# A change to a kernel

A Trainium2 kernel in raw Bass. Each change is traced through the code before it is run; then its result is given, and at the end why.

## The inputs

From the reference program:

~~~python
D_MODEL = 1024
BATCH = 1
SEQ = 512
DEPTH = 1
EPS = 1e-6
HG_HEADS = 8
HG_DK = 128
HG_DV = D_MODEL // HG_HEADS
HG_KW = HG_HEADS * HG_DK
HG_VW = HG_HEADS * HG_DV
HG_CHUNK = 32
CONV_WIDTH = D_MODEL
CONV_K = 31
IN_SIZES = (HG_KW, HG_KW, HG_VW, HG_VW, CONV_WIDTH, CONV_WIDTH, D_MODEL, D_MODEL)
IN_SPLITS = tuple(int(s) for s in np.cumsum(IN_SIZES)[:-1])
N_IN = sum(IN_SIZES)
PEER_HEADS = 8
PEER_NKEYS = 128
PEER_EXPERTS = PEER_NKEYS * PEER_NKEYS
PEER_DQ = 256
PEER_TOPK = 16
PEER_BLOCK = 128
DEPTH_2 = 2
N_MIXERS = 3
HEAD_DIM = 64
BLOCK = 128
D_FF = 4 * D_MODEL
A_HEADS = D_MODEL // HEAD_DIM
A_GROUPS = ((128, 1, 6), (512, 4, 5), (2048, 16, 5))
B_HEADS = D_MODEL // (2 * HEAD_DIM)
C_HEADS = D_MODEL // HEAD_DIM
C_KV_HEADS = 4
C_GROUP = C_HEADS // C_KV_HEADS
GRID_W = 64
ROPE_THETA = 10000.0
AXIS_ROPE_DIM = HEAD_DIM // 2
NUM_BUCKETS = 32
REL_MAX_DISTANCE = 1024
REL_BIAS_HEADS = A_HEADS
_drawn_inputs = setup_inputs
def setup_inputs(seed=0):
    out = dict(first_inputs(seed))
    for name, value in second_inputs(seed + 1).items():
        if name != "x":
            out[name + "_2"] = value
    return out
def setup_inputs(seed=0):
    import zlib
    import numpy as np
    out = dict(_drawn_inputs(seed))
    spreads = {}
    factors = {'ada_b': 2.876,
     'norm1_g': 6.731,
     'hg_norm_g': 8.0,
     'conv_b': 7.927,
     'conv_ln_g': 8.0,
     'conv_ln_b': 8.0,
     'norm2_g': 6.133,
     'norm_mix_g_2': 4.848,
     'norm_final_g_2': 8.237,
     'b_lambda_2': 4.903,
     'b_subln_g_2': 46.441,
     'norm_mlp_g_2': 3.424}
    for name, (base, spread) in spreads.items():
        noise = np.random.default_rng([zlib.crc32(name.encode()), seed]).standard_normal(out[name].shape)
        drawn = base * np.exp(spread * noise) if base else spread * noise
        out[name] = jnp.asarray(drawn.astype(out[name].dtype))
    for name, factor in factors.items():
        out[name] = (out[name] * factor).astype(out[name].dtype)
    return out
~~~

## The kernel

This version passes the check below. Parts that the changes do not touch are left out, as marked.

~~~python
from contextlib import ExitStack, contextmanager
import numpy as np
import concourse.bass as bass
from concourse import mybir
from concourse.alu_op_type import AluOpType as ALU
P = 128
T = 512
D = 1024
KT = D // P
TT = T // P
EPS = 1e-6
HEADS = 8
CONV_K = 31
LEVELS = (64, 32, 16, 8, 4, 2, 1)
PEER_HEADS, NKEYS, TOPK = 8, 128, 16
SLOTS = PEER_HEADS * TOPK
A_HEADS = 16
# ... lines 18 to 25 left out
RING = 4
BANKS = 4
# ... lines 28 to 43 left out
class Steps:
    def __init__(self, eng, sem):
        self.eng, self.sem, self.count, self.regs = eng, sem, 0, []
# ... lines 47 to 51 left out
    def mark(self, ins):
        ins.then_inc(self.sem, 1)
        self.count += 1
    def wait(self):
        self.eng.wait_ge(self.sem, self.value())
    def done(self, ins):
        self.mark(ins)
        self.wait()
    @contextmanager
    def loop(self, n, per):
        at = self.count
        with self.eng.Fori(0, n) as i:
            self.regs.append((i, per))
            yield i
            self.regs.pop()
        assert self.count - at == per, (self.count - at, per)
        self.count = at + n * per
def build(nc, panels, xT, cols, consts, lmask, keysT, oh, rel, blam, outT, gdram, adram, btab, strips_dram):
    F32 = mybir.dt.float32
    U32 = mybir.dt.uint32
    ACT = mybir.ActivationFunctionType
    AX = mybir.AxisListType
    v_, s_, g_, t_ = nc.vector, nc.scalar, nc.gpsimd, nc.tensor
    ctx = ExitStack()
    with ctx:
        def sb(name, shape, dt=F32):
            return ctx.enter_context(nc.sbuf_tensor(name, shape, dt))
        F32R = mybir.dt.float32r
        def both(name, shape):
            with nc.sbuf_tensor(name, shape, F32) as t:
                pass
            return t, ctx.enter_context(nc.sbuf_tensor(name + "_r", shape, F32R))
        def sem(name):
            return ctx.enter_context(nc.semaphore(name))
        ps = ctx.enter_context(nc.psum_tensor("ps", [P, 8, 512], F32))
        hT = sb("hT", [P, KT, T])
        BF16 = mybir.dt.bfloat16
        uT, uT_r = both("uT", [P, KT, T])
# ... lines 90 to 96 stand in the diff
        ones = sb("ones", [P, P])
        act_out = sb("act_out", [P, 1, T])
        rbs = sb("rbs", [35, 16])
        ada = sb("ada", [P, 48])
        small = sb("small", [P, 96])
        with nc.sbuf_tensor("arena", [P, 27520], F32) as arena:
            pass
# ... lines 104 to 110 stand in the diff
            a = arena[:, at:at + n]
            if len(shape) == 1:
                return a
            names = "abcd"[:len(shape)]
            return a.rearrange("p (" + " ".join(names) + ") -> p " + " ".join(names),
                               **{names[k]: shape[k] for k in range(1, len(shape))})
        og, cv, sga, sgb = (view(4096 * n, KT, T) for n in range(4))
        og_r, cv_r, sga_r = parts[:3]
        at = 4096
        ohs = arena[0:35, 20000:22048].rearrange("p (a b) -> p a b", a=2)
        gtab = arena[0:16, 23000:25048].rearrange("p (a b) -> p a b", a=2)
        lm = arena[:, 18944:19968].bitcast(U32).rearrange("p (a b) -> p a b", a=8)
        osc = view(25100, T)
        ulo = part_x
        cvh = part_x
        lam = view(25700, 4, 64)
        lamt = view(25956, 64)
        qb = view(at, 2, T)
        kb = view(at + 1024, 2, T)
        vb = view(at + 2048, 2, TT, P)
        gb = view(at + 3072, 2, T)
        eb = view(at + 4096, T)
        fb = view(at + 4608, T)
        lf = view(at + 5120, T)
        bb = view(at + 5632, T)
        eq = view(at + 6144, T)
        ek = view(at + 6656, T)
        qoff = view(at + 7168, 4, P)
        koff = view(at + 7680, 4, P)
        db = view(at + 8192, 2, T)
        sd = view(at + 9216, 2, TT, P)
        soff = view(at + 10240, 2, 6, P)
        ob = view(at + 11776, T)
        osq = view(at + 12288, T)
        sg = view(16384, 2, T)
        glu = view(16384 + 1024, T + 32)
        mu = view(16384 + 2048, T)
        qpeer = view(0, 16, T)
        gbuf = view(8192, NKEYS, P)
# ... lines 150 to 156 stand in the diff
        cand = view(24576, 2048)
        oneh = cand
        tops = sb("tops", [P, PEER_HEADS, TOPK])
# ... lines 160 to 169 stand in the diff
        qT, kT = (view(4096 * n, KT, T) for n in range(2))
        qT_r = parts[0]
        vtok = view(8192, TT, D)
        pb = view(12288, 2, 2, TT, T)
        strip = view(20480, 2, STRIP)
        pt = view(22272, 2, TT, T)
        qs = sq[:, 3:5, :]
# ... lines 177 to 183 stand in the diff
        rz = sb("rz", [P, 2, TT])
        mx = sb("mx", [P, 2, TT])
        zt = sb("zt", [P, 2, TT])
        lbt = sb("lbt", [P, 24])
        lamc = sb("lamc", [P, 4])
        subc = sb("subc", [P, 1])
        alb = view(12288, 3, T)
        w_slot = [sem(f"w_slot{i}") for i in range(RING)]
        hi_ready, lo_ready = sem("hi_ready"), sem("lo_ready")
        gemm_done = sem("gemm_done")
        bank_free = [sem(f"bank_free{i}") for i in range(BANKS)]
        x_in, c_in, in_ready = sem("x_in"), sem("c_in"), sem("in_ready")
        dve_step, ones_set = sem("dve_step"), sem("ones_set")
        sq_ready, u_ready = sem("sq_ready"), sem("u_ready")
        stat_done, rs_ms, rs_sqrt = sem("stat_done"), sem("rs_ms"), sem("rs_sqrt")
        silu_c = sem("silu_c")
        strips_out = sem("strips_out")
        tab_done, tab_sb, tab_dram = sem("tab_done"), sem("tab_sb"), sem("tab_dram")
        lb_sem = sem("lb_sem")
        f_ready, lf_ready, b_ready, ek_ready = sem("f_ready"), sem("lf_ready"), sem("b_ready"), sem("ek_ready")
        off_ready, off_done, soff_ready = sem("off_ready"), sem("off_done"), sem("soff_ready")
        d_ready, e_ready, x_ready = sem("d_ready"), sem("e_ready"), sem("x_ready")
        lvl_done, lvl_evac, v_free = sem("lvl_done"), sem("lvl_evac"), sem("v_free")
        o_copied, osq_ready, og_ready = sem("o_copied"), sem("osq_ready"), sem("og_ready")
        cv_ready, mean_done, xc_ready, cvn_ready, cvs_ready = (sem(n) for n in (
            "cv_ready", "mean_done", "xc_ready", "cvn_ready", "cvs_ready"))
# ... lines 210 to 217 stand in the diff
        a_in = [sem(f"a_in{i}") for i in range(4)]
        vt_done, vt_sb = sem("vt_done"), sem("vt_sb")
        g_in = [sem(f"g_in{i}") for i in range(2)]
        hid_ready = [sem(f"hid_ready{i}") for i in range(3)]
        strip_in = [[sem(f"strip_in{s}{i}") for i in range(2)] for s in range(2)]
        att = []
        for s in range(2):
            att.append({n: sem(f"{n}_{s}") for n in (
                "staged", "lg_done", "nm_ready", "p_ready", "pn_ready", "tr_done", "pt_ready", "av_done",
                "o_ready", "oT_ready", "lse")})
        al_ready, alb_done, alb_sb = sem("al_ready"), sem("alb_done"), sem("alb_sb")
        bsq_ready = sem("bsq_ready")
        out_done, carried = sem("out_done"), sem("carried")
        block = ctx.enter_context(nc.Block())
        def col(name, k=0):
            return cc[:, COLS[name] + k:COLS[name] + k + 1]
        @block.sync
        def _(sp):
            for j in range(RING):
                sp.dma_start(ring[:, j], panels[j]).then_inc(w_slot[j], 16)
            with sp.Fori(0, 8 * Q_END // RING - 1) as i:
                for j in range(RING):
                    sp.wait_ge(gemm_done, i * RING + (j + 1))
                    sp.dma_start(ring[:, j], panels[i * RING + (RING + j)]).then_inc(w_slot[j], 16)
            sp.wait_ge(u_ready, 72)
            sp.dma_start(outT, sq[:]).then_inc(out_done, 16)
            sp.wait_ge(out_done, 16)
        @block.tensor
        def _(pe):
            not_split = [8 * Q_HEADS]
            def start_panel(q8, j, split, unit=8):
                if unit == 4:
                    pe.wait_ge(lo_ready, q8 * 4 + (j + 1 - not_split[0]))
                    pe.wait_ge(bank_free[j], q8 * 1 + 0)
                    return
                if split:
# ... lines 254 to 258 left out
            def panel(q8, j, x, n=T, unit=8, ready=None):
# ... lines 260 to 262 left out
                for k in range(KT):
                    if ready:
                        pe.wait_ge(ready[0], ready[1] + k + 1)
                    if split:
                        wh, wl = (w[:, j % RING, k, :] for w in (high_w, ring_r))
                        xh, xl = (part[:, k, :] for part in x)
                        t_.matmul(out, wh, xh, start=(k == 0), stop=False)
                        t_.matmul(out, wh, xl, start=False, stop=False)
                        last = t_.matmul(out, wl, xh, start=False, stop=(k == KT - 1))
                    else:
                        last = t_.matmul(out, ring[:, j % RING, k, :], x[:, k, 0:n], start=(k == 0), stop=(k == KT - 1))
                last.then_inc(gemm_done, 1)
            def panel_tok(q8, j, x):
                start_panel(q8, j, True)
                for tt in range(TT):
                    out = ps[:, j % BANKS, tt * P:(tt + 1) * P]
                    for k in range(KT):
                        wh, wl = (w[:, j % RING, k, :] for w in (high_w, ring_r))
                        xh, xl = (part[:, k, tt * P:(tt + 1) * P] for part in x)
                        t_.matmul(out, xh, wh, start=(k == 0), stop=False)
                        t_.matmul(out, xl, wh, start=False, stop=False)
                        last = t_.matmul(out, xh, wl, start=False, stop=(k == KT - 1))
                last.then_inc(gemm_done, 1)
            def stat(idx, tiles, ready, at):
                if idx:
                    pe.wait_ge(rs_ms, idx)
                for k, tile in enumerate(tiles):
                    pe.wait_ge(ready, at + k + 1)
                    last = t_.matmul(ps[:, 4, :], ones[:], tile, start=(k == 0), stop=(k == len(tiles) - 1))
                last.then_inc(stat_done, 1)
            def normed(r):
                return u_ready, KT * (r + (1 if r else 0))
            def square_sum(r, k):
# ... lines 296 to 298 left out
                ins = t_.matmul(ps[:, 4, :], ones[:], sq[:, k, :], start=(k == 0), stop=(k == KT - 1))
                if k == KT - 1:
                    ins.then_inc(stat_done, 1)
# ... lines 302 to 308 left out
            for tab in range(2):
                for half in range(2):
                    last = t_.matmul(ps[0:16, 4 + 2 * tab + half, :], rbs[:], ohs[:, tab, half * 512:half * 512 + 512],
                                     start=True, stop=True)
            last.then_inc(tab_done, 1)
# ... lines 314 to 317 left out
            cvec = small[:, 0:8].unsqueeze(2)
# ... lines 319 to 321 left out
            def head_off(h):
# ... lines 323 to 325 left out
                t_.matmul(ps[:, 5, 0:P], koff[:, 0, :], qoff[:, 0, :], start=True, stop=True)
                t_.matmul(ps[:, 5, P:2 * P], koff[:, 2, :], qoff[:, 3, :], start=True, stop=True).then_inc(off_done, 1)
                t_.matmul(ps[:, 6, 0:2 * P], koff[:, 3, :], qoff[:, 1:3, :], start=True, stop=True)
                t_.matmul(ps[:, 6, 2 * P:4 * P], koff[:, 1, :], qoff[:, 1:3, :], start=True, stop=True).then_inc(off_done, 1)
            def head_level(h, hh, n):
# ... lines 331 to 337 left out
                for tt in range(TT):
                    if n < 7:
                        a = b = sq[:, n, tt * P:(tt + 1) * P]
                    else:
                        a, b = kb[:, hh, tt * P:(tt + 1) * P], qb[:, hh, tt * P:(tt + 1) * P]
                    last = t_.matmul(ps[:, bank, tt * P:(tt + 1) * P], a, b, start=True, stop=True)
                last.then_inc(lvl_done, 1)
            PAIRS = {(0, 1): 0, (2, 3): 1, (0, 2): 2, (0, 3): 3, (1, 2): 4, (1, 3): 5}
            def head_pv(h, hh):
                pe.wait_ge(soff_ready, h * 2 + 2)
                pe.wait_ge(lvl_evac, h * 8 + 9)
                for j in range(TT):
                    for i in range(j + 1):
                        S = sd[:, hh, j, :] if i == j else soff[:, hh, PAIRS[i, j], :]
                        last = t_.matmul(ps[:, 6, j * P:(j + 1) * P], vb[:, hh, i, :], S, start=(i == 0), stop=(i == j))
                last.then_inc(v_free, 1)
            def head_stat(h):
                pe.wait_ge(rs_ms, h * 1 + RS_HEAD)
                pe.wait_ge(osq_ready, h * 1 + 1)
                t_.matmul(ps[:, 4, :], ones[:], osq[:], start=True, stop=True).then_inc(stat_done, 1)
# ... lines 358 to 383 left out
            with pe.Fori(0, HEADS // 2 - 1) as i:
# ... lines 385 to 407 left out
            with pe.Fori(0, KT - 1) as i:
                for j in range(4, 8):
                    gates_panel(i + Q_GATES, j)
                for j in range(4):
                    gates_panel(i + (Q_GATES + 1), j)
            for j in range(4, 8):
                gates_panel(Q_GATES + KT - 1, j)
            for k in range(KT):
                pe.wait_ge(cv_ready, k + 1)
                last = t_.matmul(ps[:, 5, :], ones[:], cv[:, k, :], start=(k == 0), stop=(k == KT - 1))
            last.then_inc(mean_done, 1)
            for j in range(KT):
                if j == 4:
                    stat(RS_LN, [sq[:, k, :] for k in range(KT)], lnsq_ready, 0)
                panel(Q_WA, j, (uT_r, og_r), ready=None if j else (in_ready, 0))
            for j in range(KT):
                panel(Q_WB, j, (cvh, cv_r), ready=None if j else (in_ready, KT))
            for j in range(KT):
                panel(Q_WOUT, j, (uT_r, sga_r), ready=None if j else (m_ready, 0))
                behind(1, j)
            norm(1)
            for j in range(16):
                panel(Q_WQ + j // 8, j % 8, (uT_r, sq_r), ready=None if j else normed(1))
            for b in range(BANKS):
                pe.wait_ge(bank_free[b], 2 * (Q_WQ + 2))
            pe.wait_ge(ky_in, 16)
            for hp in range(16):
                if hp >= 4:
                    pe.wait_ge(sc_sb, hp - 3)
                for tt in range(TT):
                    last = t_.matmul(ps[:, hp % 4, tt * P:(tt + 1) * P], qpeer[:, hp, tt * P:(tt + 1) * P], ky[:, hp, :],
                                     start=True, stop=True)
                last.then_inc(sc_done, 1)
            pe.wait_ge(sc_sb, 16)
            for tt in range(TT):
                with pe.Fori(0, 3) as i:
# ... lines 444 to 450 stand in the diff
                    for j in range(4):
                        for par in range(2):
                            n = c * 8 + (tt * 32 + 2 * j + par)
# ... lines 454 to 461 stand in the diff
                for j in range(4):
                    panel(i + (2 * Q_PEER + PER_TILE * TT), j, (uT_r, sq_r), unit=4)
            pe.wait_ge(g_evac, 130)
            def up(q, ready=None):
                for j in range(8):
                    panel(q, j, (uT_r, sq_r), ready=None if j else ready)
            def down(s, q, par, g, r=None):
                pe.wait_ge(hid_ready[s], g * 8 + 8)
                for j in range(8):
                    panel(q, j, tuple(hid[par]))
                    if r:
                        behind(r, j)
            def hidden(s, q8, groups):
                up(q8, normed(4 if s == 1 else 6))
                with pe.Fori(0, groups // 2 - 1) as i:
                    up(i * 4 + (q8 + 1))
                    down(s, i * 4 + (q8 + 2), 0, i * 2)
                    up(i * 4 + (q8 + 3))
                    down(s, i * 4 + (q8 + 4), 1, i * 2 + 1)
                e = q8 + 2 * groups - 3
                up(e)
                down(s, e + 1, 0, groups - 2)
                down(s, e + 2, 1, groups - 1, 5 if s == 1 else 7)
            q = Q_PEER + GROUPS
            down(0, q, 0, 0)
            with pe.Fori(0, GROUPS // 2 - 1) as i:
                down(0, i * 2 + (q + 1), 1, i * 2 + 1)
                down(0, i * 2 + (q + 2), 0, i * 2 + 2)
            down(0, q + GROUPS - 1, 1, GROUPS - 1, 2)
            norm(2)
            def attention(s, r, q_qkv, q_wo):
                a = att[s]
                norm(r)
                for j in range(16):
                    panel(q_qkv + j // 8, j % 8, (uT_r, sq_r), ready=None if j else normed(r))
                def token_major(j):
# ... lines 498 to 500 left out
                    for tt in range(TT):
                        last = t_.transpose(ps[:, 4 + j % 2, tt * P:(tt + 1) * P], vf[:, j % 2, tt * P:(tt + 1) * P], ident)
                    last.then_inc(vt_done, 1)
# ... lines 504 to 511 left out
                def logits(n, par, hh):
                    pe.wait_ge(a["staged"], n * 3 + 3)
                    for qt in range(TT):
                        if not (isinstance(n, int) and n * 8 + 4 * hh + qt < 4):
                            pe.wait_ge(a["nm_ready"], n * 8 + (4 * hh + qt - 3))
                        t_.matmul(ps[:, qt, :], qs[64 * hh:64 * hh + 64, par, qt * P:(qt + 1) * P],
                                  ks[64 * hh:64 * hh + 64, par, :], start=True, stop=True).then_inc(a["lg_done"], 1)
                def values(n, par, hh, u, src):
                    for qt in range(TT):
                        pe.wait_ge(a["pn_ready"], u * 4 + (qt + 1))
                        pe.wait_ge(a["pt_ready"], u * 4 + (qt + 1))
                        for kt in range(TT):
                            last = t_.transpose(ps[:, 4 + qt % 2, kt * P:(kt + 1) * P],
                                                pb[:, par, src, qt, kt * P:(kt + 1) * P], ident)
                        last.then_inc(a["tr_done"], 1)
# ... lines 527 to 529 left out
                    for kt in range(TT):
                        last = t_.matmul(ps[:, bank, :], vs[:, par, kt, :], pt[:, hh if s == 0 else par, kt, :],
                                         start=(kt == 0), stop=(kt == TT - 1))
                    last.then_inc(a["av_done"], 1)
                def bstat(u):
                    pe.wait_ge(rs_ms, u * 1 + RS_B)
                    pe.wait_ge(bsq_ready, u * 1 + 1)
                    t_.matmul(ps[:, 7, :], ones[:], sq[:, 0, :], start=True, stop=True).then_inc(stat_done, 1)
                if s == 0:
                    logits(0, 0, 0)
                    with pe.Fori(0, 3) as i:
# ... lines 541 to 556 left out
                    for g in range(3):
                        for qt in range(TT):
                            last = t_.matmul(ps[:, g, qt * P:(qt + 1) * P], wg[:, g, qt:qt + 1].to_broadcast([P, P]), ident,
                                             start=True, stop=True)
                    last.then_inc(alb_done, 1)
                else:
                    logits(0, 0, 0)
                    logits(0, 0, 1)
                    with pe.Fori(0, 3) as i:
# ... lines 566 to 592 left out
        def _(act):
# ... lines 594 to 716 left out
            with act.Fori(0, HEADS // 2 - 2) as i:
# ... lines 718 to 724 left out
            with act.Fori(0, KT) as i:
# ... lines 726 to 730 left out
                for j in range(2, 8):
                    taken(q8, j)
                    if j in (3, 5):
                        dst = sga if j == 3 else sgb
                        s_.activation(dst[:, bass.ds(i, 1), :], ps[:, j % BANKS, :], ACT.Sigmoid).then_inc(bank_free[j % BANKS], 1)
                    else:
                        s_.activation(ada[:, bass.ds(i * 4 + (16 + n), 1)], ps[:, j % BANKS, 0:1], ACT.Identity,
                                      bias=cc[:, bass.ds(i * 4 + (COLS["ada_b"] + 16 + n), 1)]).then_inc(bank_free[j % BANKS], 1)
# ... lines 739 to 770 left out
            act.dma_start(strips_dram, bass.AP(tensor=btab.tensor, offset=P - 1, ap=[[1024, 2 * A_HEADS], [-1, P], [1, STRIP]]))\
# ... lines 772 to 775 left out
            def early(b4, j):
# ... lines 777 to 783 left out
                act.dma_start(adram[bass.ds(b4 * 4 + j, 1)].rearrange("n p t -> p n t"), act_out[:])\
                   .then_inc(a_out, 16)
            with act.Fori(0, TT) as tt:
                with act.Fori(0, 2) as i:
                    for j in range(4):
                        early(tt * PER_TILE + i, j)
                early(tt * PER_TILE + 2, 0)
                early(tt * PER_TILE + 2, 1)
                act.wait_ge(gate_in, tt * 1 + 1)
                s_.activation(slot[:, 2, :], slot[:, 2, :], ACT.Exp).then_inc(gate_exp, 1)
                early(tt * PER_TILE + 2, 2)
                early(tt * PER_TILE + 2, 3)
                act.wait_ge(g_out, tt * 64 + 16)
                with act.Fori(0, 4) as c:
                    for j in range(4):
                        for par in range(2):
                            act.wait_ge(gmm_done, tt * 32 + c * 8 + (2 * j + par + 3))
                            s_.activation(gbuf[:, :, bass.ds(c * 32 + (8 * j + 4 * par), 4)].rearrange("p i t -> p t i"),
                                          ps[:, 6 + par, :].rearrange("p (a b) -> p a b", a=4), ACT.Copy).then_inc(g_evac, 1)
                        early(tt * PER_TILE + c + 3, j)
                act.wait_ge(g_evac, tt * 32 + 34)
                for c in range(4):
                    act.dma_start(gdram[bass.ds(tt, 1), 32 * c:32 * c + 32].rearrange("s i j t -> j (s i) t"),
                                  gbuf[:, 32 * c:32 * c + 32, :]).then_inc(g_out, 16)
            with act.Fori(0, GROUPS - PER_TILE * TT // 2) as i:
                for j in range(4):
                    early(i + PER_TILE * TT, j)
            def gates(g, par):
                for k in range(8):
                    act.dma_start(gi[:, par, k, :].rearrange("p (a t) -> p a t", a=TT),
                                  gdram[:, bass.ds(g * 8 + k, 1)].rearrange("a i j t -> j (i a) t")).then_inc(g_in[par], 16)
            def fetch(m8, j, first=False):
                if not first:
                    act.wait_ge(hid_ready[0], m8 * 8 + (j - 3))
                act.dma_start(gel[:, j % 4:j % 4 + 1, :], adram[bass.ds(m8 * 8 + j, 1)].rearrange("n p t -> p n t")
# ... lines 819 to 831 left out
            def hidden(s, q8, groups):
                up(s, q8, 0, 0, first=True)
                with act.Fori(0, groups // 2 - 1) as i:
# ... lines 835 to 857 left out
            with act.Fori(0, GROUPS - PER_TILE * TT // 2) as i:
# ... lines 859 to 865 left out
            with act.Fori(0, GROUPS // 2 - 2) as i:
# ... lines 867 to 872 left out
            def attention(s, r, q_qkv):
# ... lines 874 to 879 left out
                for j in range(24):
                    taken(q_qkv, j)
                    if j < 8:
                        ins = s_.activation(qT[:, j, :], ps[:, j % BANKS, :], ACT.Copy, scale=0.125)
                    elif j < 16:
                        ins = s_.activation(kT[:, j - 8, :], ps[:, j % BANKS, :], ACT.Copy)
                    else:
                        if j >= 18:
                            act.wait_ge(vt_done, 8 * s + j - 17)
                        ins = s_.activation(vf[:, j % 2, :], ps[:, j % BANKS, :], ACT.Copy)
                    ins.then_inc(bank_free[j % BANKS], 1)
# ... lines 891 to 896 left out
                def strips(u, hh):
                    act.dma_start(strip[:, hh:hh + 1, :], strips_dram[bass.ds(u + s * A_HEADS, 1)].rearrange("u p y -> p u y"))\
# ... lines 899 to 906 left out
                def values(n, par, hh, u):
# ... lines 908 to 912 left out
                    if s == 0:
                        rows = slice(64 * hh, 64 * hh + 64)
                        s_.activation(qT[rows, bass.ds(n, 1), :] if not isinstance(n, int) else qT[rows, n:n + 1, :],
# ... lines 916 to 923 left out
                def stage(n, par):
                    sl = slice(n, n + 1) if isinstance(n, int) else bass.ds(n, 1)
                    s_.activation(qs[:, par:par + 1, :], qT[:, sl, :], ACT.Copy).then_inc(a["staged"], 1)
                    s_.activation(ks[:, par:par + 1, :], kT[:, sl, :], ACT.Copy).then_inc(a["staged"], 1)
                    vsl = slice(n * P, n * P + P) if isinstance(n, int) else bass.ds(n * P, P)
# ... lines 929 to 936 left out
                if s == 0:
                    exps(0, 0, 0)
                    with act.Fori(0, 3) as i:
# ... lines 940 to 957 left out
                    s_.activation(zs[:, 2], zs[:, 1], ACT.Ln).then_inc(a["lse"], 1)
                    act.wait_ge(a["lse"], 3)
                    s_.activation(zs[:, 1], zs[:, 0], ACT.Exp).then_inc(a["lse"], 1)
# ... lines 961 to 963 left out
                else:
                    exps(0, 0, 0)
                    exps(0, 0, 1)
                    with act.Fori(0, 3) as i:
# ... lines 968 to 991 left out
        def _(ve):
# ... lines 993 to 1010 left out
            def split_to(high, low, src):
                S.done(v_.tensor_scalar(high, src, 1.0, None, ALU.mult))
                return v_.tensor_tensor(low, src, high, ALU.subtract)
            def norm(r, gain):
# ... lines 1015 to 1019 left out
                if r in SPLIT_NORM:
                    for k in range(KT):
                        ve.wait_ge(x_high, KT * SPLIT_NORM[r] + k + 1)
                        v_.tensor_tensor((sq_r if r else ulo)[:, k, :], sq[:, k, :], uT_r[:, k, :], ALU.subtract).then_inc(u_ready, 1)
# ... lines 1024 to 1030 left out
            S.done(v_.tensor_tensor(lbt[:, 0:8], l0, lbt[:, 16:24], ALU.subtract))
            v_.tensor_tensor(lbt[:, 8:16], l1, lbt[:, 16:24], ALU.subtract).then_inc(lb_sem, 1)
# ... lines 1033 to 1051 left out
            def seg(x, L):
                y = x.rearrange("p (s w) -> p s w", w=2 * L)
                n = T // (2 * L)
                return y[:, :, 0:L], y[:, :, L:2 * L], y[:, :, L - 1:L].broadcast_to([P, n, L])
# ... lines 1056 to 1058 left out
            def head_gate(t, hh):
                newton(t + RS_HEAD)
                ve.wait_ge(o_copied, t * 1 + 2)
                S.done(v_.scalar_tensor_tensor(out=osc, in0=ob[:], scalar=cc[:, t + COLS["hgn"]:t + COLS["hgn"] + 1] if isinstance(t, int)
                                               else cc[:, bass.ds(t * 1 + COLS["hgn"], 1)], in1=rstd[:],
                                               op0=ALU.mult, op1=ALU.mult))
                to = og[:, t:t + 1, :] if isinstance(t, int) else og[:, bass.ds(t, 1), :]
                v_.tensor_tensor(to, osc.unsqueeze(1), gb[:, hh, :].unsqueeze(1), ALU.mult).then_inc(og_ready, 1)
            def head(h, hh, q8, before=True):
# ... lines 1068 to 1071 left out
                v_.tensor_scalar(fb[:], fb[:], small[:, bass.ds(h * 1 + 16, 1)], small[:, bass.ds(h * 1 + 8, 1)],
# ... lines 1073 to 1076 left out
                for n in range(TT):
                    ins = v_.tensor_tensor_scan(out=bb[:, n * P:(n + 1) * P], data0=ones[:], data1=lf[:, n * P:(n + 1) * P],
                                                initial=0.0, op0=ALU.mult, op1=ALU.add)
                ins.then_inc(b_ready, 1)
                ve.wait_ge(b_ready, h * 1 + 1)
                def differences(n):
                    l, r, m = seg(bb, LEVELS[n])
                    dl, dr, _ = seg(db[:, n % 2, :], LEVELS[n])
                    v_.tensor_tensor(dl, m, l, ALU.subtract)
                    v_.tensor_tensor(dr, r, m, ALU.subtract).then_inc(d_ready, 1)
# ... lines 1087 to 1090 left out
                S.mark(v_.tensor_tensor(qoff[:, 0:2, :], q[:, P:3 * P].rearrange("p (a b) -> p a b", a=2), eq[:, P:3 * P].rearrange("p (a b) -> p a b", a=2), ALU.mult))
                S.mark(v_.tensor_tensor(qoff[:, 3, :], q[:, 3 * P:], eq[:, 3 * P:], ALU.mult))
# ... lines 1093 to 1112 left out
                for n in range(8):
# ... lines 1114 to 1118 left out
                    v_.copy_predicated(sd[:, hh], lm[:, n, :].unsqueeze(1).broadcast_to([P, TT, P]),
                                       ps[:, bank, :].rearrange("p (a b) -> p a b", a=TT)).then_inc(lvl_evac, 1)
            head(0, 0, Q_HEADS, before=False)
            with S.loop(HEADS // 2 - 2, 24) as i:
# ... lines 1123 to 1134 left out
            with S.loop(KT, CONV_K - 1) as i:
# ... lines 1136 to 1140 left out
                c = cv[:, bass.ds(i, 1), :]
                def tap(n):
                    return cc[:, bass.ds(i * CONV_K + (COLS["conv_w"] + n), 1)]
                S.done(v_.tensor_scalar(c, glu[:, 0:T].unsqueeze(1), tap(0), cc[:, bass.ds(i * 1 + COLS["conv_b"], 1)], ALU.mult, ALU.add))
                for n in range(1, CONV_K):
                    ins = v_.scalar_tensor_tensor(out=c, in0=glu[:, n:n + T].unsqueeze(1), scalar=tap(n), in1=c, op0=ALU.mult, op1=ALU.add)
                    if n < CONV_K - 1:
                        S.done(ins)
                    else:
                        ins.then_inc(cv_ready, 1)
# ... lines 1151 to 1156 left out
            for k in range(KT):
                v_.tensor_tensor(cv[:, k, :], cv[:, k, :], mu[:], ALU.subtract).then_inc(xc_ready, 1)
# ... lines 1159 to 1164 left out
                                        op0=ALU.mult, op1=ALU.mult).then_inc(cvn_ready, 1)
                if k % 2:
                    j = 4 + k // 2
                    taken(Q_WA, j)
                    v_.tensor_tensor(sga[:, j, :], sga[:, j, :], ps[:, j % BANKS, :], ALU.mult).then_inc(bank_free[j % BANKS], 1)
            for k in range(KT):
                ve.wait_ge(cvs_ready, k + 1)
                split_to(cvh[:, k, :], cv_r[:, k, :], cv[:, k, :]).then_inc(in_ready, 1)
            for j in range(KT):
                taken(Q_WB, j)
                v_.tensor_tensor(sgb[:, j, :], sgb[:, j, :], ps[:, j % BANKS, :], ALU.mult).then_inc(bank_free[j % BANKS], 1)
                ve.wait_ge(bank_free[j % BANKS], 2 * Q_WB + j // BANKS + 1)
                S.done(v_.tensor_tensor(sga[:, j, :], sga[:, j, :], sgb[:, j, :], ALU.add))
                split_to(uT_r[:, j, :], sga_r[:, j, :], sga[:, j, :]).then_inc(m_ready, 1)
            def residual(q8, j, gain=None):
                taken(q8, j)
                if gain is not None:
                    ins = v_.scalar_tensor_tensor(out=hT[:, j, :], in0=ps[:, j % BANKS, :], scalar=ada[:, gain + j:gain + j + 1],
                                                  in1=hT[:, j, :], op0=ALU.mult, op1=ALU.add)
                else:
                    ins = v_.tensor_tensor(hT[:, j, :], ps[:, j % BANKS, :], hT[:, j, :], ALU.add)
                ins.then_inc(bank_free[j % BANKS], 1)
            for j in range(KT):
                residual(Q_WOUT, j, 16)
            gain_of(1)
            norm(1, lambda k: small[:, 32 + k:33 + k])
            def best(values_of, spare, vals, idx, first=False):
                S.done(v_.max(vals[:, 0:8], values_of))
                v_.max_index(idx[:, 0:8], vals[:, 0:8], values_of)
                S.done(v_.match_replace(spare, vals[:, 0:8], values_of, LOWEST))
                S.done(v_.max(vals[:, 8:16], spare))
                return v_.max_index(idx[:, 8:16], vals[:, 8:16], spare)
            for tt in range(TT):
                for hp in range(16):
                    if tt == 0:
                        ve.wait_ge(sc_sb, hp + 1)
# ... lines 1201 to 1212 stand in the diff
                S.mark(v_.tensor_scalar(piu[:, 0, :], posu[:], 4, None, ALU.logical_shift_right))
                S.done(v_.tensor_scalar(piu[:, 1, :], posu[:], 15, None, ALU.bitwise_and))
                S.done(v_.tensor_copy(pif, piu[:]))
                hix = ix16.rearrange("p (h s) k -> p h s k", s=2)
                for s in range(2):
                    o3 = oneh.rearrange("p (n x) -> p n x", x=TOPK)
                    S.done(v_.tensor_tensor(o3, pif[:, s, :].unsqueeze(2).broadcast_to([P, SLOTS, TOPK]),
                                            iota[:, 0:TOPK].unsqueeze(1).broadcast_to([P, SLOTS, TOPK]), ALU.is_equal))
                    o4 = oneh.rearrange("p (h n x) -> p h n x", h=PEER_HEADS, x=TOPK)
                    S.done(v_.tensor_tensor(o4, o4, hix[:, :, s, :].unsqueeze(2).broadcast_to([P, PEER_HEADS, TOPK, TOPK]), ALU.mult))
                    v_.tensor_reduce(slot[:, s, :], o3, AX.X, ALU.add).then_inc(slot_ready, 1)
                    ve.wait_ge(slot_ready, tt * 3 + (s + 1))
                g3 = slot[:, 2, :].rearrange("p (h k) -> p h k", k=TOPK)
                v_.tensor_tensor(g3, tops[:], tops[:, :, 0:1].broadcast_to([P, PEER_HEADS, TOPK]), ALU.subtract).then_inc(gate_in, 1)
# ... lines 1227 to 1245 stand in the diff
                        ve.wait_ge(g_in[par], g * 64 + (64 if par else 128))
                    other = gi[:, par, j, :]
                else:
                    other = gel[:, j % 4, :]
                if stored:
                    ve.wait_ge(a_in[j % 4], g * 32 + 16 * (j // 4 + 1))
                S.done(v_.tensor_tensor(gel[:, j % 4, :], gel[:, j % 4, :], other, ALU.mult))
                split_to(hid[par][0][:, j, :], hid[par][1][:, j, :], gel[:, j % 4, :]).then_inc(hid_ready[s], 1)
            def up(s, q, g, par):
                for j in range(8):
                    evacuated(q, j)
                    tile(s, g, j, par)
            def down(s, q):
                for j in range(8):
                    residual(q, j, 40 if s == 0 else None)
            def hidden(s, q8, groups):
                up(s, q8, 0, 0)
                with S.loop(groups // 2 - 1, 32) as i:
                    up(s, i * 4 + (q8 + 1), i * 2 + 1, 1)
                    down(s, i * 4 + (q8 + 2))
                    up(s, i * 4 + (q8 + 3), i * 2 + 2, 0)
                    down(s, i * 4 + (q8 + 4))
                e = q8 + 2 * groups - 3
                up(s, e, groups - 1, 1)
                down(s, e + 1)
                down(s, e + 2)
            def stored_down(q, g, par):
                for j in range(8):
                    tile(0, g + 1, j, 1 - par, stored=True)
                    residual(q, j, 40)
            for j in range(8):
                tile(0, 0, j, 0, stored=True)
            q = Q_PEER + GROUPS
            stored_down(q, 0, 0)
            with S.loop(GROUPS // 2 - 1, 32) as i:
                stored_down(i * 2 + (q + 1), i * 2 + 1, 1)
# ... lines 1282 to 1284 left out
            def attention(s, r):
# ... lines 1286 to 1299 left out
                def scale_a(n, par, hh):
# ... lines 1301 to 1306 left out
                    sl = slice(h, h + 1) if isinstance(h, int) else bass.ds(h, 1)
                    v_.tensor_copy(zs[:, 0, sl, :], mx[:, hh, :].unsqueeze(1))
                    S.mark(v_.tensor_copy(zs[:, 1, sl, :], zt[:, hh, :].unsqueeze(1)))
                def combine_b(n, par):
                    for qt in range(TT):
                        ve.wait_ge(a["p_ready"], n * 8 + (4 + qt + 1))
                        S.mark(v_.reciprocal(rz[:, 0, qt:qt + 1], zt[:, 0, qt:qt + 1]))
                        S.done(v_.reciprocal(rz[:, 1, qt:qt + 1], zt[:, 1, qt:qt + 1]))
                        S.mark(v_.tensor_scalar(pb[:, par, 0, qt, :], pb[:, par, 0, qt, :], rz[:, 0, qt:qt + 1], None, ALU.mult))
# ... lines 1316 to 1318 left out
                def out_b(u, par):
# ... lines 1320 to 1322 left out
                    sl = slice(u, u + 1) if isinstance(u, int) else bass.ds(u, 1)
                    split_to(uT_r[:, sl, :], qT_r[:, sl, :], rt.unsqueeze(1)).then_inc(a["oT_ready"], 1)
                if s == 0:
                    with S.loop(4, 4 * 9) as i:
# ... lines 1327 to 1333 left out
                    S.done(v_.tensor_tensor(zs[:, 0], zs[:, 0], zs[:, 2], ALU.add))
                    S.done(v_.tensor_reduce(gm[:, 0, :], zs[:, 0].rearrange("p h q -> p q h"), AX.X, ALU.max))
                    v_.tensor_tensor(zs[:, 0], zs[:, 0], gm[:, 0, :].unsqueeze(1).broadcast_to([P, A_HEADS, TT]), ALU.subtract).then_inc(a["lse"], 1)
                    ve.wait_ge(a["lse"], 4)
                    h0 = 0
                    for g, (_, _, nh) in enumerate(A_GROUPS):
                        S.done(v_.tensor_reduce(wg[:, g, :], zs[:, 1, h0:h0 + nh, :].rearrange("p h q -> p q h"), AX.X, ALU.add))
# ... lines 1341 to 1346 left out
                    v_.tensor_tensor(wg[:], wg[:], gm[:, 2, :].unsqueeze(1).broadcast_to([P, 3, TT]), ALU.mult).then_inc(al_ready, 1)
# ... lines 1348 to 1350 left out
                    for g, (_, _, nh) in enumerate(A_GROUPS):
                        for _ in range(nh):
                            rows = slice(64 * (h % 2), 64 * (h % 2) + 64)
# ... lines 1354 to 1357 left out
                else:
# ... lines 1359 to 1361 left out
                    with S.loop(3, 62) as i:
# ... lines 1363 to 1381 left out
            S.done(v_.tensor_tensor(lamc[:, 2:3], lamc[:, 1:2], lamc[:, 0:1], ALU.subtract))
# ... lines 1383 to 1390 left out
        def _(po):
            for s in (v_free, og_ready, gmm_done, g_evac, att[0]["pt_ready"], att[1]["pt_ready"], att[0]["o_ready"]):
# ... lines 1393 to 1397 left out
            with po.Fori(0, N_SPLIT // RING) as i:
                for j in range(RING):
                    po.wait_ge(hi_ready, i * RING + (j + 1))
                    g_.tensor_tensor(ring_r[:, j], ring[:, j], high_w[:, j], ALU.subtract).then_inc(lo_ready, 1)
def lay_out(inputs):
# ... lines 1403 to 1419 left out
    rest = ada[16:48].reshape(8, 4, P, KT, P)
    seq.append(np.stack([zcb, zca, rest[:, 0], zga, rest[:, 1], zgb, rest[:, 2], rest[:, 3]], 1).reshape(64, P, KT, P))
# ... lines 1422 to 1439 left out
    s_, t_ = np.arange(P)[:, None], np.arange(P)[None, :]
    masks = [((s_ // (2 * L) == t_ // (2 * L)) & (s_ % (2 * L) < L) & (t_ % (2 * L) >= L)) for L in LEVELS] + [s_ == t_]
# ... lines 1442 to 1450 left out
    member = np.zeros((3, A_HEADS), np.float32)
# ... lines 1452 to 1457 left out
    return {
        "panels": panels, "xT": f["x"][0].T.reshape(KT, P, T).transpose(1, 0, 2), "cols": cols, "consts": consts,
        "lmask": lmask, "keysT": keysT, "oh": oh, "rel": np.concatenate([f["rel_bias_2"], member], 0),
        "blam": np.broadcast_to(f["b_lambda_2"].reshape(1, 4, 64), (P, 4, 64)),
    }
def kernel(**inputs):
# ... lines 1464 to 1473 left out
    btab = nc.dram_tensor("btab", [2, A_HEADS, 1024], F32, kind="Internal").ap()
    strips_dram = nc.dram_tensor("strips_dram", [2 * A_HEADS, P, STRIP], F32, kind="Internal").ap()
# ... lines 1476 to 1480 left out
~~~

## The check

Each version is built for the chip and then run in the instruction-level simulator with its race detector on. The run must end, and the outputs must be finite and agree with the reference within bounds. A version can fail by a data race, a semaphore race, a deadlock, NaN or inf, wrong values, a read of memory that it has not written, or a refusal by the build. The simulator fills memory that was never written with NaN and refuses most reads of bytes that still belong to an earlier tile. The race detector takes semaphore waits and drains, with what follows from them, as order. Queue order serves between TensorE's matmuls and transposes, except in the row-tile case below; on another engine it does not order a compute instruction's write after an earlier compute instruction's read, whatever the distance. It also counts as data races, when nothing orders them, two engines on one PSUM bank and 32-partition quadrant, reads included; two matmuls from different row tiles of one tiling mode into one bank and quadrant; and two Pool instructions in which different Q7 cores both read or both write the same 16 partitions, the cores being counted from each operand's start partition. A wait on an engine's compute instruction covers its earlier compute instructions. Most reads of SBUF or PSUM bytes last written under another tensor's name are refused, padding included.

## Change 1, to the kernel above

~~~diff
--- before.py
+++ after.py
@@ -90,7 +90,7 @@
         ring, ring_r = both("ring", [P, RING, KT, P])
         high_w = sb("high_w", [P, RING, KT, P], F32R)
         sq, sq_r = both("sq", [P, KT, T])
-        st = sb("st", [P, 4, T])
+        st, st_r = both("st", [P, 4, T])
         ms, sr, rt, rstd = (st[:, n, :] for n in range(4))
         cc = sb("cc", [P, NCOLS])
         cst = sb("cst", [P, 2 * P])
@@ -104,7 +104,9 @@
         parts = [sb(f"part{n}", [P, KT, T], F32R) for n in range(4)]
         sb("between", [P, 20000 - 4 * KT * T])
         part_x = sb("part_x", [P, KT, T], F32R)
-        sb("rest", [P, 27520 - 20000 - KT * T])
+        sb("between2", [P, 24576 - 20000 - KT * T])
+        alow = sb("alow", [P, 8, P], F32R)
+        sb("rest", [P, 27520 - 24576 - 8 * P])
         ident, iota = cst[:, 0:P], cst[:, P:2 * P]
         def view(at, *shape):
             n = int(np.prod(shape))
@@ -150,7 +152,8 @@
         ky = view(8192, 16, P)
         srep = view(26624, P)
         arng = st[:, 0:2, :].rearrange("p a (b c) -> p (a b) c", c=P)
-        brng = st[:, 2:4, :].rearrange("p a (b c) -> p (a b) c", c=P)
+        ahigh = st_r[:, 0:2, :].rearrange("p a (b c) -> p (a b) c", c=P)
+        bhot = st_r[:, 2:4, :].rearrange("p a (b c) -> p (a b) c", c=P)
         tk = 26752
         sc16, ix16 = view(tk, 16, TOPK), view(tk + 512, 16, TOPK)
         ix16u = arena[:, tk + 256:tk + 512].bitcast(U32).rearrange("p (a b) -> p a b", b=TOPK)
@@ -160,10 +163,10 @@
         posu = sb("posu", [P, SLOTS], U32)
         piu = sb("piu", [P, 2, SLOTS], U32)
         pif = piu[:].rearrange("p a b -> p (a b)").bitcast(F32).rearrange("p (a b) -> p a b", a=2)
-        slot = sb("slot", [P, 3, SLOTS])
-        slotT = sb("slotT", [P, 3, P])
+        slot, slot_r = both("slot", [P, 4, SLOTS])
+        spare = sb("spare", [P, 2 * P])
         gsum = sb("gsum", [P, PEER_HEADS, 2])
-        crep = slotT[:].rearrange("p a b -> p (a b)")[:, 0:256]
+        crep = spare
         hid = [parts[2 * par:2 * par + 2] for par in range(2)]
         gel = view(16384, 4, T)
         gi = view(18432, 2, KT, T)
@@ -177,7 +180,7 @@
         ks = sq[:, 5:7, :]
         vf = view(22272, 2, T)
         vs = view(26368, 2, TT, P)
-        zs = slot[:, :, 0:A_HEADS * TT].rearrange("p a (b c) -> p a b c", c=TT)
+        zs = slot[:, 0:3, 0:A_HEADS * TT].rearrange("p a (b c) -> p a b c", c=TT)
         wg = sb("wg", [P, 3, TT])
         gm = sb("gm", [P, 4, TT])
         nm = sb("nm", [P, 2, TT])
@@ -210,8 +213,8 @@
         m_ready, lnsq_ready, upre = sem("m_ready"), sem("lnsq_ready"), sem("upre")
         shifted, x_high, warm = sem("shifted"), sem("x_high"), sem("warm")
         sc_done, sc_sb, ky_in = sem("sc_done"), sem("sc_sb"), sem("ky_in")
-        gate_in, gate_exp, slot_ready, slot_tr, slot_sb = (sem(n) for n in (
-            "gate_in", "gate_exp", "slot_ready", "slot_tr", "slot_sb"))
+        gate_in, gate_exp, slot_ready, slot_tr = (sem(n) for n in (
+            "gate_in", "gate_exp", "slot_ready", "slot_tr"))
         hot_ready, gmm_done, g_evac, g_out = (sem(n) for n in (
             "hot_ready", "gmm_done", "g_evac", "g_out"))
         a_out = sem("a_out")
@@ -444,7 +447,7 @@
                     for j in range(4):
                         panel(i + (2 * Q_PEER + PER_TILE * tt), j, (uT_r, sq_r), unit=4)
                 pe.wait_ge(slot_ready, 3 * (tt + 1))
-                for n in range(3):
+                for n in range(4):
                     last = t_.transpose(ps[:, 4, n * P:(n + 1) * P], slot[:, n, :], ident)
                 last.then_inc(slot_tr, 1)
                 with pe.Fori(0, 4) as c:
@@ -454,8 +457,10 @@
                             pe.wait_ge(hot_ready, n * 1 + 1)
                             pe.wait_ge(g_evac, n * 1 + 1)
                             for k in range(4):
-                                last = t_.matmul(ps[:, 6 + par, k * P:(k + 1) * P], brng[:, 4 * par + k, :],
-                                                 arng[:, 4 * par + k, :], start=True, stop=True)
+                                t_.matmul(ps[:, 6 + par, k * P:(k + 1) * P], bhot[:, 4 * par + k, :],
+                                          ahigh[:, 4 * par + k, :], start=True, stop=False)
+                                last = t_.matmul(ps[:, 6 + par, k * P:(k + 1) * P], bhot[:, 4 * par + k, :],
+                                                 alow[:, 4 * par + k, :], start=False, stop=True)
                             last.then_inc(gmm_done, 1)
                         panel(c + (2 * Q_PEER + PER_TILE * tt + 3), j, (uT_r, sq_r), unit=4)
             with pe.Fori(0, 2 * GROUPS - PER_TILE * TT) as i:
@@ -1201,12 +1206,12 @@
                     ins = best(qpeer[:, hp, tt * P:(tt + 1) * P], srep[:], sc16[:, hp, :], ix16u[:, hp, :])
                 S.done(ins)
                 S.done(v_.tensor_copy(ix16[:], ix16u[:]))
+                if tt:
+                    ve.wait_ge(gmm_done, 32 * tt + 2)
                 hsc = sc16.rearrange("p (h s) k -> p h s k", s=2)
                 S.done(v_.tensor_tensor(cand.rearrange("p (h i j) -> p h i j", h=PEER_HEADS, i=TOPK),
                                         hsc[:, :, 0, :].unsqueeze(3).broadcast_to([P, PEER_HEADS, TOPK, TOPK]),
                                         hsc[:, :, 1, :].unsqueeze(2).broadcast_to([P, PEER_HEADS, TOPK, TOPK]), ALU.add))
-                if tt:
-                    ve.wait_ge(hot_ready, tt * 32)
                 for h in range(PEER_HEADS):
                     S.mark(best(cand[:, 256 * h:256 * h + 256], crep[:], tops[:, h, :], posu[:, h * TOPK:(h + 1) * TOPK]))
                 S.wait()
@@ -1227,19 +1232,23 @@
                 ve.wait_ge(gate_exp, tt * 1 + 1)
                 S.done(v_.tensor_reduce(gsum[:, :, 0], g3, AX.X, ALU.add))
                 S.done(v_.reciprocal(gsum[:, :, 1], gsum[:, :, 0]))
-                v_.tensor_tensor(g3, g3, gsum[:, :, 1:2].broadcast_to([P, PEER_HEADS, TOPK]), ALU.mult).then_inc(slot_ready, 1)
+                S.done(v_.tensor_tensor(slot[:, 3, :].rearrange("p (h k) -> p h k", k=TOPK), g3,
+                                        gsum[:, :, 1:2].broadcast_to([P, PEER_HEADS, TOPK]), ALU.mult))
+                S.done(v_.tensor_scalar(slot_r[:, 2, :], slot[:, 3, :], 1.0, None, ALU.mult))
+                v_.tensor_tensor(slot[:, 3, :], slot[:, 3, :], slot[:, 2, :], ALU.subtract).then_inc(slot_ready, 1)
                 ve.wait_ge(slot_tr, tt * 1 + 1)
-                v_.tensor_copy(slotT[:], ps[:, 4, 0:3 * P].rearrange("p (a b) -> p a b", a=3)).then_inc(slot_sb, 1)
-                ve.wait_ge(slot_sb, tt * 1 + 1)
-                with ve.Fori(0, 16) as i:
+                slotP = ps[:, 4, :].rearrange("p (a b) -> p a b", a=4)
+                with S.loop(16, 6) as i:
                     for par in range(2):
                         ve.wait_ge(gmm_done, i * 2 + (tt * 32 + par + 1))
-                        for k in range(4):
-                            t = i * 8 + (4 * par + k)
-                            ins = v_.tensor_scalar(arng[:, 4 * par + k, :], iota[:], slotT[:, 0, bass.ds(t, 1)],
-                                                   slotT[:, 2, bass.ds(t, 1)], ALU.is_equal, ALU.mult)
-                            ins = v_.tensor_scalar(brng[:, 4 * par + k, :], iota[:], slotT[:, 1, bass.ds(t, 1)], None, ALU.is_equal)
-                        ins.then_inc(hot_ready, 1)
+                        four = slice(4 * par, 4 * par + 4)
+                        def of_slots(n):
+                            return slotP[:, n, bass.ds(i * 8 + 4 * par, 4)].unsqueeze(2).broadcast_to([P, 4, P])
+                        keys = iota.unsqueeze(1).broadcast_to([P, 4, P])
+                        S.mark(v_.tensor_tensor(ahigh[:, four, :], keys, of_slots(0), ALU.is_equal))
+                        S.done(v_.tensor_tensor(bhot[:, four, :], keys, of_slots(1), ALU.is_equal))
+                        S.done(v_.tensor_tensor(alow[:, four, :], arng[:, four, :], of_slots(3), ALU.mult))
+                        v_.tensor_tensor(ahigh[:, four, :], arng[:, four, :], of_slots(2), ALU.mult).then_inc(hot_ready, 1)
             def tile(s, g, j, par, stored=False):
                 if s == 0:
                     if j == 0:
~~~

### Trace

1. The hunks, in order.
- H1: `st` gains an F32R alias `st_r` through `both`.
- H2: `rest` is cut into `between2`, `alow` ([P,8,128] F32R, arena elements 24576 to 25600) and a shorter `rest`.
- H3: `brng` goes; `ahigh` and `bhot` are `st_r[:,0:2]` and `st_r[:,2:4]`, and `arng` stays `st[:,0:2]`.
- H4: `slot` grows to 4 rows with the alias `slot_r`; `slotT` goes; `crep = spare`.
- H5: `zs` uses `slot[:, 0:3]`.
- H6: semaphore `slot_sb` goes.
- H7: PE does four transposes into bank 4.
- H8: two accumulating matmuls per k into banks 6 and 7, reading `bhot`, `ahigh`, `alow`.
- H9: `hot_ready >= 32*tt` is removed; `gmm_done >= 32*tt+2` is added before the `cand` write.
- H10: the gate is split into high and low parts; the `slotT` copy and its wait go; the one-hots are built from bank 4 in `S.loop(16, 6)`.

2. Space and aliases. `between2` is 24576−20000−4096 = 480 elements and `rest` is 27520−24576−1024 = 1920. The sum 480+1024+1920 = 3424 equals the old `rest`. `slot` grows by 512 B and `spare` (1024 B) replaces `slotT` (1536 B), so the net growth is 0. `alow` lies on the first half of `cand = view(24576, 2048)`, which is also `oneh`.

3. `cand` against `alow`. PE reads `alow` of tile tt−1; DVE then writes `cand`. `gmm_done` is in the Pool preset list, whose amounts are left out. ACT's printed `gmm_done >= tt*32 + c*8 + 2j+par+3` for n = 0 is 3, and DVE's first wait is `>= 1`; both fit a preset of 2. Tile tt−1's last group then brings the count to 32*tt+2: 34 for tt=1, 98 for tt=3. The new wait matches. In the other direction, the last `oneh` read is the `tensor_reduce`, followed by `ve.wait_ge(slot_ready, tt*3+(s+1))`, before any `alow` write. `cand` is rewritten whole under the arena name before `best` reads it.

4. The removed `hot_ready` wait. It guarded `crep`, which lay on `slotT`; `spare` now has its own bytes. `gmm_done >= 32*tt+2` also implies `hot_ready >= 32*tt`, since PE waited for it before that group. Nothing is lost.

5. Gate split. The product goes to `slot[:,3]` with `S.done`. `slot_r[:,2]` is written from `slot[:,3]` with `S.done`; `g3`'s last reader completed one line earlier. The subtract reads `slot[:,2]` under the name `slot`, though it was last written as `slot_r`. Is that the refused read under another name? The printed passing `split_to(uT_r[:, j, :], sga_r[:, j, :], sga[:, j, :])` and `down`'s use of `sq_r` show cross-name traffic on such aliases. More directly, `split_to(cvh, cv_r, cv)` writes `cv_r` over arena bytes, and `ring_r` is written over `ring` in place. Those are writes under a second name, though, not reads. For reads, `sq`/`sq_r` are each read after a write under the same name: `sq_r` is written in `norm` and read by `panel` as `sq_r`; `uT_r` is written and read as `uT_r`; `part_x` likewise. No printed line of the passing kernel reads F32R-written bytes under the F32 name. The suspicion stays open and is followed next.

6. Names of the new reads, tile 0.
- `v_.tensor_scalar(slot_r[:, 2, :], slot[:, 3, :], ...)` writes row 2 under tensor `slot_r`.
- The next line reads `slot[:, 2, :]` under tensor `slot`. `both` creates two tensors, `name` and `name + "_r"`, over the same bytes, the first one freed by its `with ... pass`. The last write of those 512 B per partition was under `slot_r`.
- The check refuses most reads of bytes last written under another tensor's name. This read is of that kind, with no rewrite between the two lines.
- PE's `t_.transpose(..., slot[:, n, :], ident)` for n = 2 also reads row 2 under the name `slot`.
- In the loop, `ahigh[:, four]` is written as `st_r`, then `arng[:, four]` is read as `st`, twice per `par`: the same kind again.
One opening: `uT` (F32 name) has no printed use, and lines left out may read it; its uses cannot be checked here.

7. Is the build met first? `tensor_tensor` has one SBUF input and one PSUM input (`of_slots`), within the one-PSUM-input limit that the Trainium skill's PSUM page gives for VectorE. `bass.ds(i*8+4*par, 4)` reaches 127 at i=15, par=1. Four fp32 transposes of 128 columns fill bank 4's 512 columns exactly. Both matmul operands are F32R, written by DVE with F32R outputs. `slotP` is read as F32. The last loop line writes `ahigh` in place over `arng`, element for element. No printed operand breaks a rule.

8. Step count. Per `par`: one `mark` and two `done` give 3; two `par` give 6, which equals `per`. The assertion holds. The final instruction increments `hot_ready` only.

9. Loop order on DVE. `ahigh` (marked) and `bhot` (done) complete before `arng` is read; the wait on the second covers the first. The `alow` write is done before `ahigh` is overwritten. For the next use of the same half, the wait `gmm_done >= 2i+32tt+par+1` needs group n−2 finished: n=2 waits for 3, n=31 for 32, which with preset 2 is group 29. At n=0, tt=0 the wait is 1, already met; the earlier writers of `st` are in lines left out. PE's `hot_ready >= n+1` covers all four writes.

10. Bank 4. DVE now reads it through the whole loop, after `slot_tr >= tt+1`. PE in that span writes banks 6, 7 and `j % 4`; ACT reads 6, 7 and 0 to 3. The next transposes wait for `slot_ready >= 3*(tt+2)`, raised by a later DVE instruction, which covers the loop's reads. Rewrites of `slot` rows come after `slot_tr`. `slot_ready` still gets three increments per tile.

11. Accumulation. For each k, `start=True` clears the bank's bits and overwrites its 128 columns; the second matmul adds at once. Each group is closed before the next `start=True`, and earlier data stays. High plus low gives the gate, so the values would agree.

12. Weighing. No race, deadlock or build refusal follows from the printed lines. The cross-name reads of step 6 occur on every schedule; the first is the subtract that reads `slot[:, 2, :]` right after the write of `slot_r[:, 2, :]`, in tile 0. The doubt is whether the simulator treats `both` aliases more leniently than the stated rule. The forecast is a refused read of bytes owned by another tensor.

Verdict before the run: it reads memory that it has not written, or goes out of bounds (chance of passing: 30 in 100).

### Result

The version read memory that it had not written, or went out of bounds.

~~~text
RuntimeError: Attempt to read data for sbuf tensor slot (id: 36) accessed memory that's potentially conflicting with
  - slot_r (line 83, 
~~~

## Why change 1 failed

Another version passed the same check. Against the failing version:

~~~diff
--- before.py
+++ after.py
@@ -151,7 +151,6 @@
         gbuf = view(8192, NKEYS, P)
         ky = view(8192, 16, P)
         srep = view(26624, P)
-        arng = st[:, 0:2, :].rearrange("p a (b c) -> p (a b) c", c=P)
         ahigh = st_r[:, 0:2, :].rearrange("p a (b c) -> p (a b) c", c=P)
         bhot = st_r[:, 2:4, :].rearrange("p a (b c) -> p (a b) c", c=P)
         tk = 26752
@@ -163,7 +162,8 @@
         posu = sb("posu", [P, SLOTS], U32)
         piu = sb("piu", [P, 2, SLOTS], U32)
         pif = piu[:].rearrange("p a b -> p (a b)").bitcast(F32).rearrange("p (a b) -> p a b", a=2)
-        slot, slot_r = both("slot", [P, 4, SLOTS])
+        slot = sb("slot", [P, 4, SLOTS])
+        gate_high = sb("gate_high", [P, SLOTS], F32R)
         spare = sb("spare", [P, 2 * P])
         gsum = sb("gsum", [P, PEER_HEADS, 2])
         crep = spare
@@ -1234,8 +1234,9 @@
                 S.done(v_.reciprocal(gsum[:, :, 1], gsum[:, :, 0]))
                 S.done(v_.tensor_tensor(slot[:, 3, :].rearrange("p (h k) -> p h k", k=TOPK), g3,
                                         gsum[:, :, 1:2].broadcast_to([P, PEER_HEADS, TOPK]), ALU.mult))
-                S.done(v_.tensor_scalar(slot_r[:, 2, :], slot[:, 3, :], 1.0, None, ALU.mult))
-                v_.tensor_tensor(slot[:, 3, :], slot[:, 3, :], slot[:, 2, :], ALU.subtract).then_inc(slot_ready, 1)
+                S.done(v_.tensor_scalar(gate_high[:], slot[:, 3, :], 1.0, None, ALU.mult))
+                S.mark(v_.tensor_scalar(slot[:, 2, :], gate_high[:], 1.0, None, ALU.mult))
+                v_.tensor_tensor(slot[:, 3, :], slot[:, 3, :], gate_high[:], ALU.subtract).then_inc(slot_ready, 1)
                 ve.wait_ge(slot_tr, tt * 1 + 1)
                 slotP = ps[:, 4, :].rearrange("p (a b) -> p a b", a=4)
                 with S.loop(16, 6) as i:
@@ -1247,8 +1248,8 @@
                         keys = iota.unsqueeze(1).broadcast_to([P, 4, P])
                         S.mark(v_.tensor_tensor(ahigh[:, four, :], keys, of_slots(0), ALU.is_equal))
                         S.done(v_.tensor_tensor(bhot[:, four, :], keys, of_slots(1), ALU.is_equal))
-                        S.done(v_.tensor_tensor(alow[:, four, :], arng[:, four, :], of_slots(3), ALU.mult))
-                        v_.tensor_tensor(ahigh[:, four, :], arng[:, four, :], of_slots(2), ALU.mult).then_inc(hot_ready, 1)
+                        S.done(v_.tensor_tensor(alow[:, four, :], ahigh[:, four, :], of_slots(3), ALU.mult))
+                        v_.tensor_tensor(ahigh[:, four, :], ahigh[:, four, :], of_slots(2), ALU.mult).then_inc(hot_ready, 1)
             def tile(s, g, j, par, stored=False):
                 if s == 0:
                     if j == 0:
~~~

The message names the pair: a read of tensor `slot` over bytes that belong to `slot_r`. `both` declares `slot` and `slot_r` as two tensors on the same bytes. In tile 0, `v_.tensor_scalar(slot_r[:, 2, :], slot[:, 3, :], 1.0, None, ALU.mult)` writes row 2 as `slot_r`. The next line, the subtract, reads `slot[:, 2, :]` with no rewrite between. That is likely the refused read, since the PE transposes of `slot[:, n, :]` wait for the `slot_ready` increment it carries. The deciding rule is the check's own: most reads of bytes last written under another tensor's name are refused, this one among them.

The repair makes `slot` a single tensor and writes the high part into a separate F32R tensor, `gate_high`. It copies that into `slot[:, 2, :]` under the name `slot` and subtracts `gate_high[:]` directly. It also reads the one-hots as `ahigh`, the name they were written under, instead of `arng`. Every such read now uses its writer's name, so the cause of the refusal is removed.

The failing write is ordered before the read by `S.done`, so no stale or unwritten bytes are read. Whether the chip gives the intended value when F32R-written bytes are read as F32 was not run.

The trace in hindsight. The cause was reached. Step 6 decided it: `slot_r[:, 2, :]` written, `slot[:, 2, :]` read on the next line. Step 5 is false in "`down`'s use of `sq_r`": the printed `down` of the tensor engine passes `tuple(hid[par])` to `panel`, and it is `up` that passes `(uT_r, sq_r)`; the step's conclusion does not rest on it. Step 9's count is right: with preset 2, a count of 32 is 30 finished groups, so groups 0 to 29. Step 3 inferred the preset of 2 from printed waits, its lines being left out; step 9 rested on it and on left-out writers of `st`. The result settles step 12's doubt: aliases made by `both` get no leniency. The second fault, `arng` read after `ahigh`, was not reached in the run; the passing version does not have it.

To carry over. When a change writes through one of two tensors declared on the same bytes, such as an F32 and F32R pair, list every later read of those bytes and check that it uses the name of the last write.
